# A change to a kernel

A Trainium2 kernel in raw Bass. Each change is traced through the code before it is run; then its result is given, and at the end why.

## The inputs

From the reference program:

~~~python
D_MODEL = 1024
BATCH = 1
SEQ = 256
DEPTH = 1
RET_HEADS = 4
RET_HEAD_DIM = D_MODEL // 2 // RET_HEADS
RET_WIDTH = RET_HEADS * RET_HEAD_DIM
RET_CHUNK = 128
DN_HEADS = 4
DN_HEAD_DIM = D_MODEL // 2 // DN_HEADS
DN_WIDTH = DN_HEADS * DN_HEAD_DIM
DN_CHUNK = 64
CONV_WIDTH = 4
ROPE_THETA = 10000.0
N_GROUPS = 4
EXPERTS_PER_GROUP = 8
N_EXPERTS = N_GROUPS * EXPERTS_PER_GROUP
TOP_K = 2
D_EXPERT = D_MODEL // 2
N_MOD = 6
NORM_EPS = 1e-6
IN_COLS = 4 * RET_WIDTH + 4 * DN_WIDTH + 2 * DN_HEADS
N_MIXERS = 4
EPS = 1e-6
POOL_WINDOWS = (2, 4, 8, 16)
POOL_GROUP = D_MODEL // len(POOL_WINDOWS)
S5_GROUP = 16
S5_GROUPS = D_MODEL // S5_GROUP
S5_STATE = 64
S5_DT_MIN = 1e-3
S5_DT_MAX = 1e-1
LRU_WIDTH = D_MODEL
LRU_BLOCKS = 4
LRU_BLOCK = LRU_WIDTH // LRU_BLOCKS
LRU_CONV = 4
LRU_C = 8.0
SB_HEADS = 16
SB_HEAD_DIM = D_MODEL // SB_HEADS
SB_Q_BLOCK = 128
FFN_HIDDEN = 2816
FFN_CONV = 3
_drawn_inputs = setup_inputs
def setup_inputs(seed=0):
    out = dict(first_inputs(seed))
    for name, value in second_inputs(seed + 1).items():
        if name != "x":
            out[name + "_2"] = value
    return out
def setup_inputs(seed=0):
    import zlib
    import numpy as np
    out = dict(_drawn_inputs(seed))
    spreads = {}
    factors = {'norm1_w': 3.449,
     'dn_norm_w': 4.595,
     'norm2_w': 3.37,
     'b_group': 23.52,
     'b_expert': 4.678,
     'final_norm_w': 102.77,
     'norm_mix_g_2': 74.585,
     'norm_ffn_g_2': 17.694,
     'pool_b_2': 123.33,
     'ffn_conv_b_2': 34.54}
    for name, (base, spread) in spreads.items():
        noise = np.random.default_rng([zlib.crc32(name.encode()), seed]).standard_normal(out[name].shape)
        drawn = base * np.exp(spread * noise) if base else spread * noise
        out[name] = __import__('jax').numpy.asarray(drawn.astype(out[name].dtype))
    for name, factor in factors.items():
        out[name] = (out[name] * factor).astype(out[name].dtype)
    return out
~~~

## The kernel

This version passes the check below. Parts that the changes do not touch are left out, as marked.

~~~python
from contextlib import ExitStack
import numpy as np
import concourse.bass as bass
from concourse import mybir
ALU = mybir.AluOpType
ACT = mybir.ActivationFunctionType
AX = mybir.AxisListType.X
F32 = mybir.dt.float32
F32R = mybir.dt.float32r
I32 = mybir.dt.int32
U32 = mybir.dt.uint32
R = 4
SLOTS = 64
NBLK = 256 // SLOTS
# ... lines 15 to 21 stand in the diff
    def __init__(self, sem):
        self.sem, self.n, self.at = sem, 0, {}
    def up(self, *name):
        self.n += 1
        if name:
            self.at[name] = self.n
        return self.sem, 1
    def now(self):
        return self.sem, self.n
    def of(self, *name):
        return self.sem, self.at[name]
class Banks:
    def __init__(self):
        self.turn, self.count, self.kept, self.at = 0, [0] * 8, set(), {}
# ... lines 36 to 40 left out
    def take(self, name, keep):
        while self.turn % 8 in self.kept:
            self.turn += 1
        b = self.turn % 8
        self.turn += 1
        self.count[b] += 1
        self.at[name] = (b, self.count[b])
        if keep:
            self.kept.add(b)
        return b, self.count[b]
class Slots:
    def __init__(self):
        self.count, self.at, self.before, self.inside = {}, {}, {}, {}
    def place(self, name, s, transfers=1):
        self.count[s] = self.count.get(s, 0) + transfers
        self.before[name] = self.inside.get(s)
        self.inside[s] = name
        self.at[name] = (s, self.count[s])
# ... lines 59 to 67 stand in the diff
        return self.bank_free[b], k
def weights_after(i):
    if i == MIDDLE - 1:
        return MIDDLE, MIDDLE + 1
    if i == NE - 2:
        return (NE - 1,)
    return (i + 2,) if i + 2 < NE - 1 and i != MIDDLE - 2 else ()
def constants():
    p = np.arange(128)
    out = {}
    out["ident"] = np.eye(128)
# ... lines 79 to 101 left out
    out["places"] = np.tile((np.arange(128) % SLOTS)[None], (128, 1))
# ... lines 103 to 115 left out
    return np.ascontiguousarray(np.concatenate(parts, axis=1), np.float32)
def layout():
    at, out = 0, {}
# ... lines 119 to 122 left out
def program(nc, I, out):
    where, n_const = layout()
    ctx = ExitStack()
    with ctx:
        def sb(name, shape, dt=F32):
            return ctx.enter_context(nc.sbuf_tensor(name, shape, dt))
        def sem(name):
            return ctx.enter_context(nc.semaphore(name))
# ... lines 131 to 133 left out
        vrow_r = sb("vrow_r", [128, 1024], F32R)
        with ExitStack() as room_w:
            ring = room_w.enter_context(nc.sbuf_tensor("ring", [128, R, 4096], F32))
        ring_r = sb("ring_r", [128, R, 4096], F32R)
        X = sb("X", [128, 2, 1024])
        with ExitStack() as room_g:
            gates = room_g.enter_context(nc.sbuf_tensor("gates", [128, 2, 1024], F32))
        gates_r = sb("gates_r", [128, 2, 1024], F32R)
        with ExitStack() as room_m:
            MX = room_m.enter_context(nc.sbuf_tensor("MX", [128, 2, 1024], F32))
# ... lines 144 to 150 stand in the diff
        def sa(name, shape):
            return room_a.enter_context(nc.sbuf_tensor(name, shape, F32))
        arena = sa("arena", [128, 3, 4096])
        proj = sa("proj", [128, 5, 2, 512])
# ... lines 155 to 157 left out
        with ExitStack() as room_h:
            hT = room_h.enter_context(nc.sbuf_tensor("hT", [128, 8, 256], F32))
# ... lines 160 to 162 left out
        stacks = sa("stacks", [128, 3, 128])
        WR = sa("WR", [128, 8, 36])
        room_a.close()
        AH, AL = (sb(k, [128, 22, 256], F32R) for k in ("act_h", "act_l"))
# ... lines 167 to 173 stand in the diff
        s_at = [0]
        def small(n):
            a = s_at[0]
            s_at[0] += n
# ... lines 178 to 180 left out
        def ws(*shape):
            n = int(np.prod(shape))
            a = w_at[0]
            w_at[0] += n
            assert w_at[0] <= 1024
            v = part_[:, :, :].rearrange("p a b -> p (a b)")[:, a:a + n]
            if len(shape) == 2:
                return v.rearrange("p (a b) -> p a b", a=shape[0])
            if len(shape) == 3:
                return v.rearrange("p (a b c) -> p a b c", a=shape[0], b=shape[1])
            return v
        def mid(ap, n=2):
            return ap.unsqueeze(1).to_broadcast([128, n, ap.shape[1]])
# ... lines 194 to 201 left out
        def tok(n):
            return slice(n * 128, (n + 1) * 128)
        ident, incl, strict, ones = cst("ident"), cst("incl"), cst("strict"), cst("ones")
# ... lines 205 to 233 left out
        modc = small(32).rearrange("p (a c) -> p a c", a=4)
# ... lines 235 to 238 left out
        ang, kk_, cs, sn = (small(128).rearrange("p (n f) -> p n f", n=2) for _ in range(4))
# ... lines 240 to 249 left out
            return cols[:, 12 * q + c:12 * q + c + 1]
        def mixed(n, side):
            return MX[:, n, 512 * side:512 * side + 512].rearrange(heads4, h=4)
# ... lines 253 to 259 stand in the diff
        lg = L[:, :, 0:4]
        gm, ohg, sc_g, m2_g = ws(2, 1), ws(2, 4), ws(2, 4), ws(2, 1)
        pr, es, es2 = ws(2, 4, 8), ws(2, 8), ws(2, 8)
        m1, oh1, sc_1, m2_1 = ws(2, 1), ws(2, 8), ws(2, 8), ws(2, 1)
        m2, oh2, sc_2, m2_2 = ws(2, 1), ws(2, 8), ws(2, 8), ws(2, 1)
        ohg4 = ohg.unsqueeze(3).to_broadcast([128, 2, 4, 8])
# ... lines 266 to 278 stand in the diff
        SL = [RQ[0:SLOTS, 2 * i:2 * i + 2, :].rearrange("p a b -> p (a b)") for i in range(2)]
        YG = RQ[:, 6:8, :].rearrange("p a b -> p (a b)")
        SPREAD = [RQr[:, 4 + i, :] for i in range(2)]
# ... lines 282 to 285 left out
        sv, both = small(2), small(4).rearrange("p (n q) -> p n q", n=2)
        pair_m = [small(2) for _ in range(2)]
        third = small(4).rearrange("p (n g) -> p n g", n=2)
        TH = MX[:, :, :].rearrange("p n (a t) -> p (n a) t", t=256)
# ... lines 290 to 296 left out
        mm, vd, ad, gd = (Tally(sem(n)) for n in ("matmuls_done", "vector_done", "scalar_done", "gpsimd_done"))
        bank_free = [sem(f"bank_free{b}") for b in range(8)]
        banks = Banks()
        slots = [ring[:, i, :] for i in range(R)] + [arena[:, i, :] for i in range(3)]
        slot_full = [sem(f"slot_full{s}") for s in range(R + 3)]
        half_full = [sem(f"half_full{s}") for s in range(R + 3)]
        units = Slots()
        HIGH = 3
# ... lines 305 to 313 left out
        def part_views(s):
            kind, i, half = parts[s]
            slot, cs = units.at[kind, i][0], slice(2048 * half, 2048 * half + 2048)
            high = ring_r[:, HIGH, 2048 * (s % 2):2048 * (s % 2) + 2048]
# ... lines 318 to 334 left out
        def filled_half(name):
            s, k = units.at[name]
            return half_full[s], 16 * (k - phase_a.get(s, 0))
# ... lines 338 to 346 stand in the diff
        chosen, places_ready, ffn_rows, split_ready, act_ready = (
            sem(n) for n in ("chosen", "places_ready", "ffn_rows", "split_ready", "act_ready"))
        silu_c, qkv_act, qk_squared, softplus_step, qk_exp, exp_decay, head_sq = (
            sem(n) for n in ("silu_c", "qkv_act", "qk_squared", "softplus_step", "qk_exp", "exp_decay", "head_sq"))
        gate_exp, second_sq, mix_rows, w_high, tap_ready, act_high = (
            sem(n) for n in ("gate_exp", "second_sq", "mix_rows", "w_high", "tap_ready", "act_high"))
        pow_ready, gate_rows, decay_ready, masked_ready, rotated, ret_rows, z_weighted, angles = (
# ... lines 354 to 362 stand in the diff
        first_sq, third_sq, weighted_half, pool_scaled = (sem(n) for n in ("first_sq", "third_sq", "weighted_half", "pool_scaled"))
        main = Route(sem, "", [(e, 0) for e in range(NE)], mm, bank_free, banks)
        more = Route(sem, "more_", [(e, blk) for e in range(NE) for blk in range(1, NBLK)],
                     Tally(sem("more_matmuls_done")), [sem(f"more_bank_free{b}") for b in range(8)], Banks())
        more_full, more_used = [sem(f"more_full{i}") for i in range(3)], {}
        more_vd = Tally(sem("more_vector_done"))
        more_places_ready, more_shares_ready = sem("more_places_ready"), sem("more_shares_ready")
        def tensor_program(pe):
            def take(*name, keep=False):
                b, k = banks.take(name, keep)
                if k > 1:
                    pe.wait_ge(bank_free[b], k - 1)
                return PS[b]
            def turn_over(n):
                b = banks.next()
                if banks.count[b]:
                    pe.wait_ge(bank_free[b], banks.count[b])
# ... lines 380 to 391 left out
            def four_chunks(ps, s, n, kind, first=False, final=False):
                half = parts[s][2]
                _, high, low = part_views(s)
# ... lines 395 to 417 left out
            def column_total(seg, half, ps=None):
# ... lines 419 to 423 left out
                i.then_inc(*mm.up("columns", seg, half))
# ... lines 425 to 429 left out
            pe.wait_ge(const_in, 16)
# ... lines 431 to 700 left out
            pe.wait_ge(chosen, 1)
            pe.matmul(ps[:, 0:32], strict, SM[:, 0, :], start=True, stop=True)
            pe.matmul(ps[:, 32:64], ones, SM[:, 0, :], start=True, stop=False)
            pe.matmul(ps[:, 32:64], strict, SM[:, 1, :], start=False, stop=True).then_inc(*mm.up("rank"))
            ps = take("sizes")
            pe.matmul(ps[:, 0:32], ones, SM[:, 0, :], start=True, stop=False)
            pe.matmul(ps[:, 0:32], ones, SM[:, 1, :], start=False, stop=True).then_inc(*mm.up("sizes"))
            def places():
                ps = take("places", 0)
                for i in range(4):
                    pe.wait_ge(places_ready, i + 1)
                    pe.matmul(ps[:, 0:NE], Q[i], flat[i // 2][:, i % 2, :], start=(i == 0),
                              stop=(i == 3)).then_inc(*mm.up("places", 0, i))
# ... lines 714 to 719 left out
            def more_lists(blk):
                for name, ready in (("places", more_places_ready), ("shares", more_shares_ready)):
                    b, k = more.banks.take((name, blk), False)
                    if k > 1:
                        pe.wait_ge(more.bank_free[b], k - 1)
                    for i in range(4):
                        pe.wait_ge(ready, 4 * (blk - 1) + i + 1)
                        pe.matmul(PS[b][:, 0:NE], Q[i], flat[i // 2][:, i % 2, :], start=(i == 0),
                                  stop=(i == 3)).then_inc(*more.mm.up(name, blk, i))
            def aside():
                ps = take("fcol")
                pe.transpose(ps[:, 0:96], stacks[0:96, 1, :], ident[0:96, 0:96])
                pe.transpose(ps[:, 96:192], stacks[0:96, 2, :], ident[0:96, 0:96]).then_inc(*mm.up("fcol"))
# ... lines 733 to 738 left out
            pe.wait_ge(overflow_known, 1)
            some = pe.value_load(flag_i[0:1, 0:1], min_val=0, max_val=1)
            with pe.If(some > 0):
                for b in range(8):
                    if b not in banks.kept:
                        pe.wait_ge(bank_free[b], banks.count[b])
# ... lines 745 to 748 left out
                for b in range(8):
                    if more.banks.count[b]:
                        pe.wait_ge(more.bank_free[b], more.banks.count[b])
            tensor_experts(pe, main, acc, MIDDLE, NE, None, None, None)
            turn_over(11)
            banks.kept.clear()
            tensor_last(pe, take, turn_over)
        def expert_weights(E, kind, i):
            if E is main:
                return unit((kind, i), 1024 if kind == "w2" else 512), filled_half((kind, i)), filled((kind, i))
            s = ("w1", "w3", "w2").index(kind)
            full = (more_full[s], 16 * (i + 1))
            return ring[:, s, :].rearrange("p (a b) -> p a b", b=1024 if kind == "w2" else 512), full, full
        def tensor_experts(pe, E, acc, low, high, aside, before_first, behind_first):
            def take(*name, keep=False):
                b, k = E.banks.take(name, keep)
# ... lines 765 to 800 stand in the diff
                        pe.wait_ge(*(half3 if k == 0 else full3))
                    t = pe.matmul(ps[64:64 + SLOTS, :], XTe[i % 2][:, k, :], u3[:, k, :], start=(k == 0), stop=(k == 7))
                    if k == 3:
                        t.then_inc(*E.mm.up("up_half", i))
                t.then_inc(*E.mm.up("up", i))
            def turn_h(i):
# ... lines 807 to 809 left out
                for c in range(4):
                    t = pe.transpose(ps[:, c * SLOTS:(c + 1) * SLOTS], src[:, c, :], ident[0:SLOTS, 0:SLOTS])
# ... lines 812 to 825 left out
            def combine(i):
                if not acc:
                    for n in range(2):
                        for j in range(2):
                            acc.append(take("x2", n, j, keep=True))
                            pe.matmul(acc[-1][:, :], ident, X[:, n, 512 * j:512 * j + 512], start=True, stop=False)
                pe.wait_ge(E.spread_ready, i + 1)
                pe.wait_ge(E.low_rows, 2 * i + 2)
                final = E is main and i == NE - 1
                for n in range(2):
                    for j in range(2):
                        t = pe.matmul(acc[2 * n + j][:, :], SPREAD[i % 2][:, tok(n)], YB[i % 2][:, j, :], start=False, stop=final)
                        if final:
# ... lines 839 to 852 stand in the diff
                    up(i + 1)
# ... lines 854 to 861 stand in the diff
                    combine(i - 1)
                down(i)
                if before_last:
# ... lines 865 to 868 left out
            combine(high - 1)
# ... lines 870 to 962 left out
        def vector_program(ve):
            pow_at = [0]
            def full(*name):
                ve.wait_ge(*mm.of(*name))
                return PS[banks.at[name][0]]
            def free(*name):
                return bank_free[banks.at[name][0]], 1
# ... lines 970 to 988 left out
            def lower(s):
                src, high, low = part_views(s)
# ... lines 991 to 999 left out
                ve.tensor_tensor(modc[:, s4, :], ps[:, :, 0], b_mod[:, seg, :], ALU.add).then_inc(*free("columns", seg))
# ... lines 1001 to 1080 left out
                ve.tensor_tensor(AT[:, n], v4(ps), BT[:, n], ALU.mult).then_inc(*free("at", n))
# ... lines 1082 to 1156 left out
            def mixed_low(n, g):
                ps = full("m_turned", n, g)
                ve.wait_ge(mixed_high, 2 * g + n + 1)
                ve.tensor_tensor(hTr[:, 4 * g:4 * g + 4, tok(n)], ps[:, :].rearrange("p (c t) -> p c t", c=4),
                                 row_high[g][:, :, tok(n)].bitcast(F32), ALU.subtract).then_inc(*free("m_turned", n, g))
# ... lines 1162 to 1164 left out
            for n in range(2):
# ... lines 1166 to 1171 left out
                ve.tensor_tensor(mixed(n, 1), OR[n], segment(4, n), ALU.mult).then_inc(dn_rows, 1)
# ... lines 1173 to 1177 left out
            ve.wait_ge(*drained("columns", 4))
# ... lines 1179 to 1181 left out
            ve.tensor_tensor(WRS, WR[:, :, :], modc[:, 3, :].unsqueeze(2).to_broadcast([128, 8, 36]), ALU.mult).then_inc(router_scaled, 1)
# ... lines 1183 to 1193 left out
            def copy_x1(n):
                ps = full("x1_turned", n, 1)
                ve.tensor_copy(hT[:, 4:8, tok(n)], ps[:, :].rearrange("p (c t) -> p c t", c=4)).then_inc(*free("x1_turned", n, 1))
# ... lines 1197 to 1208 left out
            def first_max(v, k, rev, m, oh, sc, m2_):
# ... lines 1210 to 1213 left out
                ve.tensor_tensor(sc, sc, mid(rev), ALU.mult).then_inc(*vd.up())
# ... lines 1215 to 1217 left out
                ve.tensor_tensor(oh, sc, bc(m2_, 2, k), ALU.is_equal).then_inc(*vd.up())
# ... lines 1219 to 1224 left out
            first_max(es, 8, cst("rev8"), m1, oh1, sc_1, m2_1)
            ve.scalar_tensor_tensor(es2, oh1, -3.0e38, es, ALU.mult, ALU.add).then_inc(*vd.up())
            ve.wait_ge(*vd.now())
            first_max(es2, 8, cst("rev8"), m2, oh2, sc_2, m2_2)
            for k, oh in enumerate((oh1, oh2)):
                ve.tensor_tensor(M[k], oh.unsqueeze(2).to_broadcast([128, 2, 4, 8]), ohg4, ALU.mult).then_inc(*vd.up())
# ... lines 1231 to 1263 stand in the diff
                ve.wait_ge(*vd.now())
                for i in range(4):
                    k, n = i // 2, i % 2
                    ve.wait_ge(*mm.of("places", 0, i))
                    ve.tensor_scalar(Q[i], cst("places"), slot[:, k, n:n + 1], gate[:, k, n:n + 1], ALU.is_equal,
                                     ALU.mult).then_inc(shares_ready, 1)
            def shares():
                ve.wait_ge(*mm.of("shares", 0, 3))
                ve.tensor_copy(of_block(gate_of, 0), PS[banks.at["shares", 0][0]][:, 0:NE]).then_inc(*free("shares", 0))
            def more_lists(blk):
                ve.wait_ge(*(more_vd.now() if blk > 1 else vd.now()))
                ve.tensor_scalar(slot, slot, -float(SLOTS), None, ALU.add).then_inc(*more_vd.up())
                ve.wait_ge(*more_vd.now())
                for i in range(4):
                    k, n = i // 2, i % 2
                    ve.wait_ge(*(more.mm.of("shares", blk - 1, i) if blk > 1 else mm.of("shares", 0, i)))
                    ve.tensor_scalar(Q[i], cst("places"), slot[:, k, n:n + 1], cst("ids")[:, i:i + 1], ALU.is_equal,
# ... lines 1281 to 1289 stand in the diff
                                     ALU.mult).then_inc(more_shares_ready, 1)
                ve.wait_ge(*more.mm.of("shares", blk, 3))
                b = more.banks.at["shares", blk][0]
                ve.tensor_copy(of_block(gate_of, blk), PS[b][:, 0:NE]).then_inc(more.bank_free[b], 1)
            def gate_values():
                ve.tensor_reduce(cnt, full("sizes")[:, 0:32], AX, ALU.max).then_inc(*free("sizes"))
                ve.wait_ge(*drained("sizes"))
                ve.tensor_scalar(flag_i[:, :], cnt, SLOTS + 0.5, None, ALU.is_gt).then_inc(overflow_known, 1)
# ... lines 1298 to 1310 left out
            def behind_first():
# ... lines 1312 to 1314 left out
                gate_total(11)
                ve.wait_ge(*drained("total", 10))
                ve.wait_ge(*drained("total", 11))
# ... lines 1318 to 1326 stand in the diff
                ve.tensor_tensor(v_pb, v_pb, v_psc, ALU.mult).then_inc(*vd.up("bias_scaled"))
            vector_experts(ve, main, 0, MIDDLE, aside, places, gate_values, behind_first)
            ve.wait_ge(overflow_known, 1)
            some = ve.value_load(flag_i[0:1, 0:1], min_val=0, max_val=1)
            with ve.If(some > 0):
                ve.wait_ge(*mm.of("combine", MIDDLE - 1))
                for blk in range(1, NBLK):
                    more_lists(blk)
                ve.wait_ge(*more.drained("shares", NBLK - 1))
                vector_experts(ve, more, 0, len(more.jobs), None, None, None, None)
# ... lines 1337 to 1372 stand in the diff
                if i > 1:
                    ve.wait_ge(*E.mm.of("turn_h", i - 2))
                ve.tensor_tensor(HD[i % 2], SL[i % 2], ps[64:64 + SLOTS, :], ALU.mult).then_inc(*free("up", i))
            def turn_h(i):
# ... lines 1377 to 1379 left out
                ve.tensor_copy(HTe[i % 2], ps[:, 0:4 * SLOTS].rearrange("p (c s) -> p c s", c=4)).then_inc(*free("turn_h", i))
            def gated_rows(i):
                col = NBLK * E.jobs[i][0] + E.jobs[i][1]
                if i > 1:
                    ve.wait_ge(*E.mm.of("combine", i - 2))
                ve.tensor_scalar(SPREAD[i % 2], rows, row_of[:, col:col + 1], None, ALU.is_equal).then_inc(E.spread_ready, 1)
# ... lines 1386 to 1388 left out
                ve.scalar_tensor_tensor(YG, ps[:, :], gate_of[:, col:col + 1], g2x, ALU.mult, ALU.mult).then_inc(*free("down", i))
            def low_part(i):
                for j in range(2):
                    own, other = slice(64 * j, 64 * j + 64), slice(64 - 64 * j, 128 - 64 * j)
                    ve.wait_ge(E.high_rows, 2 * i + j + 1)
# ... lines 1394 to 1415 stand in the diff
                if not (E is main and i == NE - 3):
                    low_part(i)
                if before_last:
# ... lines 1419 to 1427 left out
        def vector_last(ve, full, free, newton):
# ... lines 1429 to 1449 left out
            ve.wait_ge(finals_in, 48)
# ... lines 1451 to 1462 left out
            def base(n):
                ve.wait_ge(*vd.of("norms", n))
                ve.scalar_tensor_tensor(X[:, n, :], V[n], both[:, n, 0:1], v_pb, ALU.mult, ALU.add).then_inc(*vd.up("base", n))
# ... lines 1466 to 1469 left out
            def pooled(n, gg):
                gs = col_range(gg)
                ve.wait_ge(*vd.of("base", n))
                ve.tensor_tensor(X[:, n, gs], X[:, n, gs], full("pooled", n, gg)[:, :], ALU.add).then_inc(*free("pooled", n, gg))
# ... lines 1474 to 1509 left out
            def lower(h):
# ... lines 1511 to 1513 left out
                low = WL[:, h % 2, :].rearrange("p (c n) -> p c n", n=src.shape[2])
# ... lines 1515 to 1544 left out
        def scalar_program(ac):
            def full(*name):
                ac.wait_ge(*mm.of(*name))
                return PS[banks.at[name][0]]
            def free(*name):
                return bank_free[banks.at[name][0]], 1
# ... lines 1551 to 1580 left out
            for c in range(4):
                for n in range(2):
                    ac.activation(hT[:, c, tok(n)], full("x_turned", n, 0)[:, c * 128:(c + 1) * 128], ACT.Identity,
                                  scale=modc[:, 1, c:c + 1], bias=modc[:, 0, c:c + 1]).then_inc(
# ... lines 1585 to 1590 left out
            def higher(s):
                kind, i, _ = parts[s]
                src, high, _ = part_views(s)
# ... lines 1594 to 1691 left out
            def turn_mixed(n, g):
                ps = full("m_turned", n, g)
                ac.copy(row_high[g][:, :, tok(n)], ps[:, :].rearrange("p (c t) -> p c t", c=4)).then_inc(mixed_high, 1)
# ... lines 1695 to 1716 left out
            row_squares("x1_sq", 0, src=X[:, 0, :], junk=MX[:, 0, :], to=ss[:, 0:1])
            for n in range(2):
                ps = full("x1_turned", n, 0)
                ac.copy(hT[:, 0:4, tok(n)], ps[:, :].rearrange("p (c t) -> p c t", c=4)).then_inc(*free("x1_turned", n, 0))
            ac.wait_ge(x1_ready, 2)
# ... lines 1722 to 1735 stand in the diff
            ac.activation(e2, e2, ACT.Exp).then_inc(gate_exp, 1)
            def aside():
                ac.wait_ge(*vd.of("g2x"))
                ac.dma_start(v_ffn, I["norm_ffn_g_2"][0, :].partition_broadcast(128)).then_inc(ffn_gain_in, 16)
            scalar_experts(ac, main, 0, MIDDLE, aside)
            ac.wait_ge(overflow_known, 1)
            some = ac.value_load(flag_i[0:1, 0:1], min_val=0, max_val=1)
            with ac.If(some > 0):
                ac.wait_ge(*mm.of("combine", MIDDLE - 1))
                scalar_experts(ac, more, 0, len(more.jobs), None)
# ... lines 1746 to 1751 stand in the diff
                ps = PS[E.banks.at["up", i][0]]
                if i > 1:
# ... lines 1754 to 1773 stand in the diff
                if aside and i == 4:
                    aside()
        def scalar_last(ac, full, free, row_squares):
            def squares(n):
                ac.activation(MX[:, n, col_range(1)], full("x2", n, 1)[:, :], ACT.Square,
                              accum_out=ss[:, 2 * n + 1:2 * n + 2]).then_inc(first_sq, 1)
                ac.wait_ge(weighted_half, n + 1)
                ac.activation(MX[:, n, col_range(0)], full("x2", n, 0)[:, :], ACT.Square,
# ... lines 1782 to 1784 left out
                ac.activation(MX[:, n, :], V[n], ACT.Square, accum_out=sv[:, n:n + 1]).then_inc(second_sq, 1)
            def mix(n):
                ac.wait_ge(*vd.of("norms", n))
                ac.wait_ge(second_sq, n + 1)
                ac.activation(MX[:, n, :], V[n], ACT.Copy, scale=both[:, n, 1:2]).then_inc(mix_rows, 1)
            def high(h):
# ... lines 1791 to 1801 left out
            for c in range(1, 8, 2):
                ac.activation(hT[:, c, :], full("mix", c)[:, 0:256], ACT.Copy, scale=fcol[:, 176 + c:177 + c]).then_inc(*free("mix", c))
# ... lines 1804 to 1810 left out
            for n in range(2):
                for g in range(2):
                    ps = full("f_turned", n, g)
                    ac.copy(HH[:, 4 * g:4 * g + 4, tok(n)], ps[:, :].rearrange("p (c t) -> p c t", c=4)).then_inc(act_high, 1)
            def tap_first(h):
                for a in range(2):
# ... lines 1817 to 1820 left out
                    ac.activation(y, ps[:, 0:256], ACT.Identity, scale=ffn_tap(2, m), bias=ffn_tap(3, m)).then_inc(tap_ready, 1)
# ... lines 1822 to 1825 left out
            def act_top(h):
                ac.wait_ge(gated, h + 1)
# ... lines 1828 to 1846 left out
        def gpsimd_program(po):
# ... lines 1848 to 1874 left out
            def masked(level):
                for n in range(2):
# ... lines 1877 to 1882 left out
                    po.tensor_tensor(LT[level % 2][:, n], AT[:, n], mid(masks[:, level, :], 4), ALU.mult).then_inc(masked_ready, 1)
# ... lines 1884 to 1902 left out
            def weight_z(n):
                po.wait_ge(*drained("proj", 4, n))
                po.tensor_tensor(segment(4, n), segment(4, n), mid(dnw, 4), ALU.mult).then_inc(z_weighted, 1)
# ... lines 1906 to 1911 left out
            po.wait_ge(small_in, SMALL_LOADS)
            po.tensor_copy(posf, posi[:, :]).then_inc(*gd.up())
            po.wait_ge(consts2_in, 16)
            po.wait_ge(*gd.now())
            for n in range(2):
                po.tensor_scalar(ang[:, n, :], cst("freq"), posf[:, n:n + 1], None, ALU.mult).then_inc(*gd.up())
# ... lines 1918 to 1923 left out
            for cc in (C1, C2, C3):
                po.wait_ge(*gd.now())
                po.tensor_scalar(cs, kk_, -cc, None, ALU.mult).then_inc(*gd.up())
                po.wait_ge(*gd.now())
                po.tensor_tensor(ang, ang, cs, ALU.add).then_inc(*gd.up())
# ... lines 1929 to 1931 left out
            po.tensor_scalar(cs, cs, -1.0, float(np.pi / 2), ALU.mult, ALU.add).then_inc(angles, 1)
# ... lines 1933 to 1946 left out
            head_power(4, 1)
            row_power("x1_sq", 0, n=0)
            row_power("x1_sq", 1, n=1)
# ... lines 1950 to 1983 stand in the diff
            for n in range(2):
                po.wait_ge(*vd.of("means", n))
                root(tms[n][1][:, 0:2], pair_m[n])
# ... lines 1987 to 1989 left out
            for h in range(22):
# ... lines 1991 to 1993 left out
                po.tensor_tensor(y0, y0, y1, ALU.mult).then_inc(gated, 1)
        def sync_program(sp):
            def used(name):
                if name == ("high",):
                    return mm.of("wo", 1, 1)
                kind, i = name
# ... lines 2000 to 2008 left out
            def used_half(name):
                kind = name[0]
# ... lines 2011 to 2020 left out
            def small_load(dst, src):
                sp.dma_start(dst, src).then_inc(small_in, 16)
# ... lines 2023 to 2030 left out
            sp.wait_ge(stacks_in, 32)
# ... lines 2032 to 2041 left out
            sp.dma_start(AB[:, :, 0:8], w_in[:, :, 4096:4104]).then_inc(early_in, 16)
            sp.dma_start(alog, I["a_log"][0, :].partition_broadcast(128)).then_inc(early_in, 16)
            sp.dma_start(dtb, I["dt_bias"][0, :].partition_broadcast(128)).then_inc(early_in, 16)
            sp.dma_start(CB[:, :], I["consts"][:, 258:n_const]).then_inc(consts2_in, 16)
            small_load(dnw, I["dn_norm_w"][0, :].partition_broadcast(128))
            sp.dma_start(posi[:, :], I["positions"].rearrange("b (n p) -> p (b n)", p=128),
                         allow_slow_non_contiguous=True).then_inc(small_in, 16)
# ... lines 2049 to 2075 left out
            def expert(kind, e):
# ... lines 2077 to 2106 left out
            some = sp.value_load(flag_i[0:1, 0:1], min_val=0, max_val=1)
            with sp.If(some > 0):
                sp.wait_ge(*mm.of("down", MIDDLE - 1))
                N = len(more.jobs)
                def load_more(s, i):
                    kind = ("w1", "w3", "w2")[s]
# ... lines 2113 to 2203 left out
~~~

## The check

Each version is built for the chip and then run in the instruction-level simulator with its race detector on. The run must end, and the outputs must be finite and agree with the reference within bounds. A version can fail by a data race, a semaphore race, a deadlock, NaN or inf, wrong values, a read of memory that it has not written, or a refusal by the build. The simulator fills memory that was never written with NaN and refuses most reads of bytes that still belong to an earlier tile. The race detector takes semaphore waits and drains, with what follows from them, as order. Queue order serves between TensorE's matmuls and transposes, except in the row-tile case below; on another engine it does not order a compute instruction's write after an earlier compute instruction's read, whatever the distance. It also counts as data races, when nothing orders them, two engines on one PSUM bank and 32-partition quadrant, reads included; two matmuls from different row tiles of one tiling mode into one bank and quadrant; and two Pool instructions in which different Q7 cores both read or both write the same 16 partitions, the cores being counted from each operand's start partition. A wait on an engine's compute instruction covers its earlier compute instructions. Most reads of SBUF or PSUM bytes last written under another tensor's name are refused, padding included.

## Change 1, to the kernel above

~~~diff
--- before.py
+++ after.py
@@ -15,7 +15,6 @@
 NE = 32
 SPARE = 9999.0
 MIDDLE = NE // 2
-DIRECT = 2
 SMALL_LOADS = 12 * 16
 WINDOWS = (2, 4, 8, 16)
 class Tally:
@@ -59,9 +58,9 @@
 class Route:
     def __init__(self, sem, p, jobs, done, bank_free, banks):
         self.p, self.jobs = p, jobs
-        self.mm, self.gathered = done, [sem(f"{p}gathered{i}") for i in range(4)]
+        self.mm = done
         self.high_rows, self.low_rows, self.spread_ready = (sem(p + n) for n in ("high_rows", "low_rows", "spread_ready"))
-        self.xt_ready, self.silu_done = sem(p + "xt_ready"), sem(p + "silu_done")
+        self.picked, self.silu_done = sem(p + "picked"), sem(p + "silu_done")
         self.bank_free, self.banks = bank_free, banks
     def drained(self, *name):
         b, k = self.banks.at[name]
@@ -144,7 +143,6 @@
         MXr = sb("MX_r", [128, 2, 1024], F32R)
         S = sb("S", [128, 3250])
         posi = sb("posi", [128, 2], I32)
-        idx = sb("idx", [128, 128], U32)
         row_of, gate_of = sb("row_of", [128, 128]), sb("gate_of", [128, 128])
         flag_i = sb("flag_i", [128, 1], I32)
         room_a = ctx.enter_context(ExitStack())
@@ -167,7 +165,6 @@
         WH, WL = (sb(k, [128, 2, 2048], F32R) for k in ("w_h", "w_l"))
         HH, HL = (sb(k, [128, 8, 256], F32R) for k in ("h_h", "h_l"))
         PS = [ctx.enter_context(nc.psum_tensor(f"ps{i}", [128, 512], F32)) for i in range(8)]
-        xs = nc.dram_tensor("rows_scratch", (256, 1024), F32, kind="Internal").ap()
         def cst(name):
             a, n = where[name]
             return C[:, a:a + n] if a < 258 else CB[:, a - 258:a - 258 + n]
@@ -253,7 +250,7 @@
         def segment(seg, n):
             return proj[:, seg, n, :].rearrange(heads4, h=4)
         WRS = S[:, angles_at:angles_at + 288].rearrange("p (c n) -> p c n", c=8)
-        pick = hT[:, 4:6, :].rearrange("p a b -> p (a b)")[:, 0:DIRECT * 128].rearrange("p (n e s) -> p n e s", e=DIRECT, n=2)
+        pick = hT[:, 4:6, :].rearrange("p a b -> p (a b)")[:, 0:4 * SLOTS].rearrange("p (n e s) -> p n e s", e=2, n=2)
         v_ffn, v_fin, v_psc, v_pb = gates[:, 1, :], room, gates[:, 0, :], vrow[:, :]
         flat_p = proj[:, :, :, :].rearrange("p a b c -> p (a b c)")
         L = ws(2, 36)
@@ -266,13 +263,14 @@
         M = [ws(2, 4, 8), ws(2, 4, 8)]
         flat = [m.rearrange("p n g e -> p n (g e)") for m in M]
         SM, slot, cnt = ws(2, 32), ws(2, 2), ws(1)
-        pps = [ws(2, 32), ws(2, 32)]
+        pps, place_of = [ws(2, 32), ws(2, 32)], ws(2, 32)
         Q = [KT[:, i, :] for i in range(4)]
         gate = small(4).rearrange("p (k n) -> p k n", k=2)
         eg, zs, e2, den = ws(2, 4), ws(2, 1), ws(2, 1), ws(2, 1)
         fcol = small(192)
         rows = cst("masks")[:, 128:384]
-        XG = [flat_p[64 * (i // 2):64 * (i // 2) + SLOTS, 1024 * (i % 2):1024 * (i % 2) + 1024] for i in range(4)]
+        XR = flat_p[:, 0:2048].rearrange("p (n d) -> p n d", n=2)
+        XT2 = flat_p[:, 2048:3072].rearrange("p (e c s) -> p e c s", e=2, c=8)
         XTe = [flat_p[:, 2048 + 512 * i:2560 + 512 * i].rearrange("p (c s) -> p c s", c=8) for i in range(2)]
         HD = [flat_p[0:SLOTS, 3072 + 512 * i:3584 + 512 * i] for i in range(2)]
         HTe = [flat_p[:, 4096 + 256 * i:4352 + 256 * i].rearrange("p (c s) -> p c s", c=4) for i in range(2)]
@@ -338,9 +336,9 @@
         def drained(*name):
             b, k = banks.at[name]
             return bank_free[b], k
-        (const_in, stacks_in, mods_in, consts2_in, x_in, early_in, small_in, rows_stored, finals_in, ffn_gain_in,
+        (const_in, stacks_in, mods_in, consts2_in, x_in, early_in, small_in, finals_in, ffn_gain_in,
          stored) = (sem(n) for n in ("const_in", "stacks_in", "mods_in", "consts2_in", "x_in", "early_in", "small_in",
-                                     "rows_stored", "finals_in", "ffn_gain_in", "stored"))
+                                     "finals_in", "ffn_gain_in", "stored"))
         ada_half = sem("ada_half")
         crep_ready, rows_ready, qk_ready, vn_ready, dn_rows, x1_ready = (
             sem(n) for n in ("crep_ready", "rows_ready", "qk_ready", "vn_ready", "dn_rows", "x1_ready"))
@@ -354,9 +352,7 @@
             sem(n) for n in ("pow_ready", "gate_rows", "decay_ready", "masked_ready", "rotated", "ret_rows",
                              "z_weighted", "angles"))
         ab_zeroed, chunk_ready_a, chunk_ready_v = sem("ab_zeroed"), sem("chunk_ready_a"), sem("chunk_ready_v")
-        zeroed, rows_made, gated = (sem(n) for n in ("zeroed", "rows_made", "gated"))
-        router_scaled, h2_rows, picked, direct_scaled, direct_ready = (
-            sem(n) for n in ("router_scaled", "h2_rows", "picked", "direct_scaled", "direct_ready"))
+        rows_made, gated, router_scaled, h2_rows = (sem(n) for n in ("rows_made", "gated", "router_scaled", "h2_rows"))
         overflow_known, shares_ready = sem("overflow_known"), sem("shares_ready")
         split_high, split_low, rows_high, rows_low, mixed_high, gate2_in = (
             sem(n) for n in ("split_high", "split_low", "rows_high", "rows_low", "mixed_high", "gate2_in"))
@@ -765,36 +761,25 @@
                 if k > 1:
                     pe.wait_ge(E.bank_free[b], k - 1)
                 return PS[b]
-            def direct_rows():
-                pe.wait_ge(h2_rows, 2)
-                pe.wait_ge(picked, 2)
+            def picks(p):
+                if E is main and p == 0:
+                    pe.wait_ge(h2_rows, 2)
+                pe.wait_ge(E.picked, 2 * p + 2)
                 for g in range(2):
-                    ps = take("direct", g)
+                    ps = take("pick", p, g)
                     for c in range(4 * g, 4 * g + 4):
                         o = 128 * (c % 4)
                         for n in range(2):
-                            t = pe.matmul(ps[:, o:o + 128], MX[:, n, c * 128:(c + 1) * 128],
+                            t = pe.matmul(ps[:, o:o + 128], XR[:, n, c * 128:(c + 1) * 128],
                                           pick[:, n, :, :].rearrange("p e s -> p (e s)"), start=(n == 0), stop=(n == 1))
-                    t.then_inc(*mm.up("direct", g))
-            def turn_x(i):
-                ps = take("turn_x", i)
-                src = XG[i % 4].rearrange("s (c p) -> s c p", c=8)
-                r0 = 64 * (i % 4 // 2)
-                pe.wait_ge(E.gathered[i % 4], 16 * (i // 4 + 1 - (1 if E is main and i % 4 < DIRECT else 0)))
-                for c in range(8):
-                    t = pe.transpose(ps[:, c * SLOTS:(c + 1) * SLOTS], src[:, c, :], ident[r0:r0 + SLOTS, r0:r0 + SLOTS])
-                t.then_inc(*E.mm.up("turn_x", i))
+                    t.then_inc(*E.mm.up("pick", p, g))
             def up(i):
                 u1, half1, full1 = expert_weights(E, "w1", i)
                 u3, half3, full3 = expert_weights(E, "w3", i)
                 ps = take("up", i)
-                direct = E is main and i < DIRECT
-                if not direct:
-                    pe.wait_ge(E.xt_ready, i + 1 - (DIRECT if E is main else 0))
                 for k in range(8):
-                    if direct and k % 4 == 0:
-                        pe.wait_ge(direct_ready, 2 * i + k // 4 + 1)
                     if k % 4 == 0:
+                        pe.wait_ge(*E.drained("pick", i // 2, k // 4))
                         pe.wait_ge(*(half1 if k == 0 else full1))
                     pe.matmul(ps[0:SLOTS, :], XTe[i % 2][:, k, :], u1[:, k, :], start=(k == 0), stop=(k == 7))
                     if k % 4 == 0:
@@ -839,14 +824,10 @@
                             t.then_inc(*mm.up("x2", n, j))
                 if not final:
                     t.then_inc(*E.mm.up("combine", i))
+            picks(low // 2)
             if before_first:
-                direct_rows()
                 before_first()
-            else:
-                turn_x(low)
             up(low)
-            if not before_first:
-                turn_x(low + 1)
             for i in range(low, high):
                 before_last = E is main and i == NE - 2
                 if i + 1 < high and not before_last:
@@ -854,8 +835,8 @@
                 if E is main and i == NE - 1:
                     combine(i - 1)
                 turn_h(i)
-                if i + 2 < high:
-                    turn_x(i + 2)
+                if i % 2 == 0 and i + 2 < high:
+                    picks(i // 2 + 1)
                 if behind_first and i == low:
                     behind_first()
                 if i > low and not (E is main and i >= NE - 2):
@@ -1231,33 +1212,26 @@
             ve.wait_ge(*vd.now())
             ve.tensor_tensor(SM, flat[0], flat[1], ALU.add).then_inc(chosen, 1)
             rank = full("rank")[:, 0:64].rearrange("p (n c) -> p n c", n=2)
-            first_places = cst("places")[:, 0:SLOTS].unsqueeze(1).to_broadcast([128, DIRECT, SLOTS])
-            for n in range(2):
-                ve.tensor_tensor(pick[:, n, :, :], first_places, rank[:, n, 0:DIRECT].unsqueeze(2).to_broadcast([128, DIRECT, SLOTS]),
-                                 ALU.is_equal).then_inc(*vd.up())
+            ve.wait_ge(chosen, 1)
+            ve.scalar_tensor_tensor(place_of, rank, -SPARE, SM, ALU.add, ALU.mult).then_inc(*vd.up("place_of"))
             ve.wait_ge(*vd.now())
-            ve.wait_ge(chosen, 1)
-            for n in range(2):
-                ve.tensor_tensor(pick[:, n, :, :], pick[:, n, :, :], SM[:, n, 0:DIRECT].unsqueeze(2).to_broadcast([128, DIRECT, SLOTS]),
-                                 ALU.mult).then_inc(picked, 1)
+            for i in range(2):
+                vector_pick(ve, main, i)
             ve.tensor_tensor(pps[0], flat[0], rank, ALU.mult).then_inc(*vd.up())
             ve.tensor_tensor(pps[1], flat[1], rank, ALU.mult).then_inc(*free("rank"))
             ve.wait_ge(*vd.now())
             ve.tensor_reduce(slot[:, 0, :], pps[0], AX, ALU.add).then_inc(*vd.up())
             ve.wait_ge(*drained("rank"))
             ve.tensor_reduce(slot[:, 1, :], pps[1], AX, ALU.add).then_inc(*vd.up())
-            def places(between):
+            def places():
                 ve.wait_ge(*vd.now())
                 for i in range(4):
                     k, n = i // 2, i % 2
                     ve.tensor_scalar(Q[i], cst("places"), slot[:, k, n:n + 1], cst("ids")[:, i:i + 1], ALU.is_equal,
                                      ALU.mult).then_inc(places_ready, 1)
-                between()
                 ve.wait_ge(*mm.of("places", 0, 3))
                 ps = PS[banks.at["places", 0][0]]
-                for to in (idx, row_of):
-                    i = ve.tensor_scalar(of_block(to, 0), ps[:, 0:NE], SPARE, None, ALU.add)
-                i.then_inc(*free("places", 0))
+                ve.tensor_scalar(of_block(row_of, 0), ps[:, 0:NE], SPARE, None, ALU.add).then_inc(*free("places", 0))
             def of_block(to, blk):
                 return to[:, :].rearrange("p (e b) -> p e b", b=NBLK)[:, :, blk]
             def share_masks():
@@ -1281,9 +1255,7 @@
                                      ALU.mult).then_inc(more_places_ready, 1)
                 ve.wait_ge(*more.mm.of("places", blk, 3))
                 b = more.banks.at["places", blk][0]
-                for to in (idx, row_of):
-                    i = ve.tensor_scalar(of_block(to, blk), PS[b][:, 0:NE], SPARE, None, ALU.add)
-                i.then_inc(more.bank_free[b], 1)
+                ve.tensor_scalar(of_block(row_of, blk), PS[b][:, 0:NE], SPARE, None, ALU.add).then_inc(more.bank_free[b], 1)
                 for i in range(4):
                     k, n = i // 2, i % 2
                     ve.tensor_scalar(Q[i], cst("places"), slot[:, k, n:n + 1], gate[:, k, n:n + 1], ALU.is_equal,
@@ -1318,9 +1290,7 @@
                 for i in range(2):
                     ve.tensor_copy(g2x[64 * i:64 * i + 64, :], gates[64 * i:64 * i + 64, 1, 512 * i:512 * i + 512]).then_inc(*vd.up("g2x"))
                 ve.wait_ge(*vd.of("g2x"))
-                ve.wait_ge(zeroed, 1)
                 ve.wait_ge(rows_made, 4)
-                ve.wait_ge(rows_stored, 32)
             def aside():
                 ve.tensor_copy(fcol, full("fcol")[:, 0:192]).then_inc(*free("fcol"))
                 ve.wait_ge(finals_in, 48)
@@ -1337,36 +1307,19 @@
                 ve.wait_ge(*more.mm.now())
             vector_experts(ve, main, MIDDLE, NE, None, None, None, None)
             vector_last(ve, full, free, newton)
+        def vector_pick(ve, E, i):
+            expert, blk = E.jobs[i]
+            if i > 1:
+                ve.wait_ge(*E.mm.of("pick", i // 2 - 1, 1))
+            ve.scalar_tensor_tensor(pick[:, :, i % 2, :], place_of[:, :, expert:expert + 1].to_broadcast([128, 2, SLOTS]),
+                                    SPARE - SLOTS * blk, mid(cst("places")[:, 0:SLOTS]), ALU.add,
+                                    ALU.is_equal).then_inc(E.picked, 1)
         def vector_experts(ve, E, first, end, aside, places, gate_values, behind_first):
             def full(*name):
                 ve.wait_ge(*E.mm.of(*name))
                 return PS[E.banks.at[name][0]]
             def free(*name):
                 return E.bank_free[E.banks.at[name][0]], 1
-            def turn_x(i):
-                ps = full("turn_x", i)
-                if i > 1:
-                    ve.wait_ge(*E.mm.of("up", i - 2))
-                ve.tensor_tensor(XTe[i % 2], ps[:, :].rearrange("p (c s) -> p c s", c=8),
-                                 modc[:, 3, :].unsqueeze(2).to_broadcast([128, 8, SLOTS]), ALU.mult).then_inc(*free("turn_x", i))
-                ve.wait_ge(*E.drained("turn_x", i))
-                ve.tensor_tensor(XTe[i % 2], XTe[i % 2], modc[:, 2, :].unsqueeze(2).to_broadcast([128, 8, SLOTS]),
-                                 ALU.add).then_inc(E.xt_ready, 1)
-            def direct_rows():
-                for i in range(DIRECT):
-                    for g in range(2):
-                        cs = slice(4 * g, 4 * g + 4)
-                        rows_of = full("direct", g)[:, :].rearrange("p (c e s) -> p c e s", c=4, e=DIRECT)[:, :, i, :]
-                        t = ve.tensor_tensor(XTe[i][:, cs, :], rows_of, modc[:, 3, cs].unsqueeze(2).to_broadcast([128, 4, SLOTS]),
-                                             ALU.mult)
-                        if i == DIRECT - 1:
-                            t.then_inc(*free("direct", g))
-                            ve.wait_ge(*main.drained("direct", g))
-                        else:
-                            t.then_inc(direct_scaled, 1)
-                            ve.wait_ge(direct_scaled, 2 * i + g + 1)
-                        ve.tensor_tensor(XTe[i][:, cs, :], XTe[i][:, cs, :], modc[:, 2, cs].unsqueeze(2).to_broadcast([128, 4, SLOTS]),
-                                         ALU.add).then_inc(direct_ready, 1)
             def up(i):
                 ps = full("up", i)
                 ve.wait_ge(E.silu_done, i + 1)
@@ -1394,22 +1347,22 @@
                     ve.tensor_tensor(YB[i % 2][other, j, :], YG[own, :], YB[i % 2][own, j, :].bitcast(F32),
                                      ALU.subtract).then_inc(E.low_rows, 1)
             if E is main and first == 0:
-                places(direct_rows)
+                places()
                 gate_values()
-                up(first)
             else:
-                turn_x(first)
-                up(first)
-                turn_x(first + 1)
+                vector_pick(ve, E, first)
+                vector_pick(ve, E, first + 1)
+            up(first)
             for i in range(first, end):
                 before_last = E is main and i == NE - 2
+                if i % 2 == 0 and i + 2 < end:
+                    vector_pick(ve, E, i + 2)
+                    vector_pick(ve, E, i + 3)
                 if i + 1 < end and not before_last:
                     up(i + 1)
                 turn_h(i)
                 if before_last:
                     low_part(i - 1)
-                if i + 2 < end:
-                    turn_x(i + 2)
                 if behind_first and i == first:
                     behind_first()
                 gated_rows(i)
@@ -1722,14 +1675,14 @@
             row_squares("x1_sq", 1, src=X[:, 1, :], junk=MX[:, 1, :], to=ss[:, 1:2])
             ac.wait_ge(*vd.of("rr"))
             for n in range(2):
-                ac.activation(MX[:, n, :].rearrange("t (c p) -> t c p", c=8), X[:, n, :].rearrange("t (p c) -> t c p", c=8),
+                ac.activation(XR[:, n, :].rearrange("t (c p) -> t c p", c=8), X[:, n, :].rearrange("t (p c) -> t c p", c=8),
                               ACT.Copy, scale=rr[:, n:n + 1]).then_inc(h2_rows, 1)
-                ac.wait_ge(h2_rows, n + 1)
-                ac.dma_start(xs[tok(n), :], MX[:, n, :]).then_inc(rows_stored, 16)
             ac.dma_start(gates[:, 1, :], I["b_ada"][0, 5120:6144].partition_broadcast(128)).then_inc(gate2_in, 16)
             ac.dma_start(v_fin, I["final_norm_w"].partition_broadcast(128)).then_inc(finals_in, 16)
             ac.dma_start(v_psc, I["pool_scale_2"][0, :].partition_broadcast(128)).then_inc(finals_in, 16)
             ac.dma_start(v_pb, I["pool_b_2"][0, :].partition_broadcast(128)).then_inc(finals_in, 16)
+            ac.wait_ge(*drained("columns", 3))
+            scalar_rows(ac, main, 0)
             ac.wait_ge(*vd.of("eg"))
             ac.activation(eg, eg, ACT.Exp).then_inc(gate_exp, 1)
             ac.wait_ge(*vd.of("e2"))
@@ -1746,6 +1699,15 @@
                 ac.wait_ge(*more.mm.now())
             scalar_experts(ac, main, MIDDLE, NE, None)
             scalar_last(ac, full, free, row_squares)
+        def scalar_rows(ac, E, p):
+            for c in range(8):
+                if c % 4 == 0:
+                    ac.wait_ge(*E.mm.of("pick", p, c // 4))
+                b = E.banks.at["pick", p, c // 4][0]
+                i = ac.activation(XT2[:, :, c, :], PS[b][:, 128 * (c % 4):128 * (c % 4) + 128].rearrange("p (e s) -> p e s", e=2),
+                                  ACT.Identity, scale=modc[:, 3, c:c + 1], bias=modc[:, 2, c:c + 1])
+                if c % 4 == 3:
+                    i.then_inc(E.bank_free[b], 1)
         def scalar_experts(ac, E, first, end, aside):
             def up(i):
                 ac.wait_ge(*E.mm.of("up", i))
@@ -1754,20 +1716,21 @@
                     ac.wait_ge(*E.drained("up", i - 2))
                 ac.activation(SL[i % 2], ps[0:SLOTS, :], ACT.Silu).then_inc(E.silu_done, 1)
             def high(i):
-                if E is main and i == 0:
-                    ac.wait_ge(rows_stored, 32)
-                    ac.wait_ge(*mm.of("direct", 1))
                 if i > 1:
                     ac.wait_ge(*E.mm.of("combine", i - 2))
                 ac.wait_ge(*E.drained("down", i))
                 for j in range(2):
                     own = slice(64 * j, 64 * j + 64)
                     ac.copy(YB[i % 2][own, j, :], YG[own, :]).then_inc(E.high_rows, 1)
+            if E is not main or first:
+                scalar_rows(ac, E, first // 2)
             up(first)
             for i in range(first, end):
                 before_last = E is main and i == NE - 2
                 if i + 1 < end and not before_last:
                     up(i + 1)
+                if i % 2 == 0 and i + 2 < end:
+                    scalar_rows(ac, E, i // 2 + 1)
                 high(i)
                 if before_last:
                     up(i + 1)
@@ -1950,34 +1913,7 @@
             po.wait_ge(*mm.of("x1_turned", 1, 1))
             for j in range(4):
                 po.tensor_scalar(rows[:, 64 * j:64 * j + 64], cst("places")[:, 0:64], 64.0 * j, None, ALU.add).then_inc(rows_made, 1)
-            po.wait_ge(dn_rows, 2)
-            po.memset(flat_p[:, 0:1024], 0.0)
-            po.memset(flat_p[:, 1024:2048], 0.0).then_inc(zeroed, 1)
-            gpsimd_gathers(po, main, 0, MIDDLE)
-            po.wait_ge(overflow_known, 1)
-            some = po.value_load(flag_i[0:1, 0:1], min_val=0, max_val=1)
-            with po.If(some > 0):
-                po.wait_ge(*mm.of("turn_x", MIDDLE - 1))
-                gpsimd_gathers(po, more, 0, len(more.jobs))
-                po.wait_ge(*more.mm.now())
-            gpsimd_gathers(po, main, MIDDLE, NE)
             gpsimd_last(po)
-        def gpsimd_gathers(po, E, first, end):
-            if E is more:
-                po.wait_ge(*more.drained("places", NBLK - 1))
-            elif first == 0:
-                po.wait_ge(*drained("places", 0))
-                po.wait_ge(rows_stored, 32)
-                po.wait_ge(zeroed, 1)
-            for i in range(first, end):
-                direct = DIRECT if E is main else 0
-                if i < direct:
-                    continue
-                col = E.jobs[i][0] * NBLK + E.jobs[i][1]
-                if i > direct + 3:
-                    po.wait_ge(*E.mm.of("turn_x", i - 4))
-                po.indirect_dma_start(XG[i % 4], None, xs, bass.IndirectOffsetOnAxis(ap=idx[0:SLOTS, col:col + 1], axis=0),
-                                      bounds_check=255, oob_is_err=False).then_inc(E.gathered[i % 4], 16)
         def gpsimd_last(po):
             def root(y, m):
                 po.tensor_tensor(y, m, half.to_broadcast([128, m.shape[1]]), ALU.pow).then_inc(pow_ready, 1)
~~~

### Trace

1. Hunks in order.
- `DIRECT`, `gathered`, `xt_ready`, `idx`, `xs`, `rows_stored`, `zeroed` and the `direct_*` semaphores go. `picked` becomes one semaphore per Route.
- `pick` keeps 256 columns of `hT[:, 4:6]`. `place_of` is new in `ws`. `XR` is `flat_p[:, 0:2048]` and `XT2` is `flat_p[:, 2048:3072]`.
- TensorE: `picks(p)` replaces `direct_rows` and `turn_x`, and `up` waits on `drained("pick", ...)`.
- VectorE: `place_of`, `vector_pick`; one `row_of` write per list; the `turn_x` arithmetic goes.
- ScalarE: rows go to `XR` instead of `MX`; `scalar_rows` writes `XT2`.
- GpSimd: the memsets, the gathers and its `If` go.

2. Space and shapes. `ws` asserts at most 1024. The printed requests are: L 72, group part 20, `pr/es/es2` 96, two firsts 72, M 128, `SM/slot/cnt` 69, `pps` 128, `place_of` 64, `eg/zs/e2/den` 14, in all 663. `XT2` index e*512 + c*64 + s equals `XTe[e][:, c, s]`, so `up` reads the same bytes under the same name. `idx` is removed, so SBUF use falls.

3. Are the picks numerically right? `place_of = (rank - 9999) * SM` gives rank - 9999 for a chosen expert and 0 otherwise. `vector_pick` adds 9999 - 64*blk and compares with 0..63. For blk 0: rank 5 gives 5, a match; rank 70 gives 70, no match; unchosen gives 9999, no match. For blk 2: rank 130 gives 2; unchosen gives 9871. All values are small integers, exact in fp32. The operand shapes are [128,2,64] on both inputs and the output, and all start at partition 0. The `place_of` instruction has one PSUM input, `rank`, and one SBUF input, which the Trainium skill's PSUM page allows VectorE.

4. Order around `place_of`. `SM` is written with `chosen`, and `ve.wait_ge(chosen, 1)` precedes the read. `full("rank")` waits for the matmul. `ve.wait_ge(*vd.now())` precedes the first two picks. The rank bank is freed by `pps[1]`, a later VectorE instruction, which covers the read.

5. Is `pick` overwritten while TensorE reads it? Experts 2 and 3 wait `pick` (0,1); experts 16 and 17 wait (7,1); 30 and 31 wait (14,1). The increment is on the last matmul of group 1. For `more`, jobs 0 and 1 have no such wait, but VectorE has waited `mm.of("combine", MIDDLE - 1)`, after main pick 7 on the in-order TensorE. On return VectorE waits `more.mm.now()`. Counts: `picks(p)` asks 2p+2: 2 at p=0, 4 at p=1, 32 at p=15, matching one increment per expert. The 96 `more` jobs pair evenly.

6. `XR`. ScalarE writes it after `vd.of("rr")`; it is proj segments 0 and 1. The removed GpSimd memset of these bytes waited only `dn_rows` 2; `rr` needs the x1 rows, later in VectorE's program than the `dn_rows` increments, so their readers are covered. All 2048 columns are written: n=0 and n=1, 1024 each. TensorE waits `h2_rows` 2 before the first pick. `HD` (3072 up) and `HTe` (4096 up) do not touch it, so it survives to `picks(15)` at i=28.

7. `XT2` has a single pair buffer. Can `scalar_rows(1)` overwrite rows that `up(0)` or `up(1)` reads? ScalarE at i=0 runs `up(1)` first, which waits `mm.of("up", 1)`, the last matmul; then the rows. At i=2 it has waited up 3. At 16, `scalar_rows(8)` follows `up(15)` at i=14. At i=30 no rows follow, since 32 is not below the end. In the other direction, `up(i)` waits `drained("pick", i//2, 0)` before k=0 and group 1 before k=4; the freeing activation is the last of its four and covers the others.

8. Scale and bias. ScalarE waits `drained("columns", 3)`, while VectorE's `WRS` waits columns 4 before using `modc[:, 3]`. Is the scale unordered? `scalar_rows(0)` also waits the pick matmul, which waits `picked`, a VectorE increment after that wait. The scale column is ordered through this chain, and likewise the shift column by the printed wait.

9. Pick matmuls. Four column ranges share one bank, each `start` at n=0 and `stop` at n=1, finished before the next range starts. The skill's PSUM page says `first_mm` clears bits over the bank, not data, so completed ranges stay. Eight ranges of 128 columns fill two banks.

10. Deadlock at the start. TensorE runs `picks(0)` before `places`. VectorE issues `picked` before `places()`, without needing TensorE beyond rank. ScalarE runs `scalar_rows(0)` before the `eg` exponential; a VectorE wait on `gate_exp` ahead of the picks would close a cycle. No printed line from `chosen` to the picks holds one; lines 1219 to 1224 and `gate_values`' tail are left out. Group choice and expert choice need logits only, and the exponentials serve gate shares.

11. Deadlock in steady state, with four accumulator banks kept and four rotating. Takes for even i: up(i+1), turn(i), pk0, pk1, down(i), up(i+2), turn(i+1), down(i+1). pk0 reuses turn(i-1), pk1 reuses down(i-1), both freed in VectorE's previous iteration. down(i) reuses up(i+1), freed after silu. turn(i+1) and down(i+1) reuse pk0 and pk1, freed by `scalar_rows`, which ScalarE runs before `high(i)`. VectorE's two picks at i need only the preceding pair's matmuls. At MIDDLE: pk0, pk1, up16, up17, then turn16 reuses pk0, freed by `scalar_rows(8)`. No cycle appears.

12. Removed waits. `rows_stored` and the `direct` wait in `high(0)` protected `MX`; the rows no longer go there. ScalarE's own junk squares into `MX` are covered by `rr`. The removed `h2_rows` waits before the `gates`, `v_fin` and `vrow` DMAs separated only activations that touch `X` and `XR`; earlier work is covered by `rr`. GpSimd now reaches `gpsimd_last` sooner, but its first `root` there waits `vd.of("means", n)`, and the `more` path counts on `more_vd`.

13. Lifetimes of `place_of` and `pick` now reach i=28. Whether an unseen line reuses those bytes cannot be told; no printed line writes them.

14. Forecast: no fault follows from the printed lines. The riskiest new access is ScalarE's rewrite of `XT2`, closed by `ac.wait_ge(*E.mm.of("up", i))` for the odd expert before `scalar_rows`. The remaining doubt is the longer life of `pick` and `place_of`. The version is expected to pass.

Verdict before the run: it passes the check (chance of passing: 79 in 100).

### Result

The version passed the check. It also gave the right result on a Trainium2 chip.

## Why change 1 passed

A near version failed with a data race:

~~~text
PsumBankConflict: PSUM bank conflict (core 0): Activation READ(ps2) and the earlier PE WRITE(ps2) both use PSUM bank 2, partitions 0-31, and nothing orders them: the earlier instruction is PE instruction #988 and engine Activation is only synchronized with PE instructions through #982.
Prior Instruction I-1361 :  PE Matmult out=[dt.float32@ps2_set+384:[[512, 128], [1, 128]]] in=[dt.float32@hT_set+1152:[[2048, 128], [1, 128]], dt.float32@proj_set+1408:[[5120, 128], [1, 128]]] start_tensor_calc=False stop_tensor_calc=True tile_size=(128, 128) tile_position=(0, 0)  update:S[matmuls_done]++1
[cut]
~~~

From that version to this one:

~~~diff
--- before.py
+++ after.py
@@ -773,5 +773,5 @@
                             t = pe.matmul(ps[:, o:o + 128], XR[:, n, c * 128:(c + 1) * 128],
                                           pick[:, n, :, :].rearrange("p e s -> p (e s)"), start=(n == 0), stop=(n == 1))
-                        t.then_inc(*E.mm.up("pick", p, c))
+                    t.then_inc(*E.mm.up("pick", p, g))
             def up(i):
                 u1, half1, full1 = expert_weights(E, "w1", i)
@@ -1311,5 +1311,5 @@
             expert, blk = E.jobs[i]
             if i > 1:
-                ve.wait_ge(*E.mm.of("pick", i // 2 - 1, 7))
+                ve.wait_ge(*E.mm.of("pick", i // 2 - 1, 1))
             ve.scalar_tensor_tensor(pick[:, :, i % 2, :], place_of[:, :, expert:expert + 1].to_broadcast([128, 2, SLOTS]),
                                     SPARE - SLOTS * blk, mid(cst("places")[:, 0:SLOTS]), ALU.add,
@@ -1702,5 +1702,6 @@
         def scalar_rows(ac, E, p):
             for c in range(8):
-                ac.wait_ge(*E.mm.of("pick", p, c))
+                if c % 4 == 0:
+                    ac.wait_ge(*E.mm.of("pick", p, c // 4))
                 b = E.banks.at["pick", p, c // 4][0]
                 i = ac.activation(XT2[:, :, c, :], PS[b][:, 128 * (c % 4):128 * (c % 4) + 128].rearrange("p (e s) -> p e s", e=2),
~~~

In `picks`, four 128-column ranges share one PSUM bank, and `scalar_rows` reads that bank range by range. The place most easily broken is a ScalarE read while TensorE still writes a later range of the same bank. The task's checker rules count two engines on one bank and 32-partition quadrant as a race when nothing orders them, and the Trainium skill's PSUM page says such a collision raises a hardware error even at disjoint columns.

Here `t.then_inc(*E.mm.up("pick", p, g))` stands after the loop over c, and `ac.wait_ge(*E.mm.of("pick", p, c // 4))` therefore covers all eight matmuls of the bank.

The near version incremented per c and waited per c. Its message names an Activation read of ps2 against PE #988, with ScalarE synchronized only through #982. #988 writes `ps2_set+384` from `proj_set+1408`, which is 1024 + 384: n = 1, c = 3. Six instructions earlier is likely c = 0, n = 1, so ScalarE had likely waited only for the first range. The later refill of the bank is held by `take`'s wait on `bank_free`, which `scalar_rows` increments at c % 4 == 3.

The trace in hindsight. Step 5 names the fact that decided it, the increment on a group's last matmul. The `drained("pick", ...)` waits of step 7 order TensorE's `up` behind ScalarE, not ScalarE's reads behind the pick matmuls; no step asked whether ScalarE reads a bank that TensorE is still filling.

Step 6 says the memset "waited only `dn_rows` 2": GpSimd had also waited `mm.of("x1_turned", 1, 1)` before it. Step 13 says "no printed line writes them": `copy_x1` writes `hT[:, 4:8]` before the picks, and `scalar_last` writes `hT[:, c, :]` after the experts. That write falls outside the lifetime that the step asks about, so only the step's wording is too wide.

Steps 10 and 13 rested on left-out lines; the pass settles both doubts for this run. The overflow path through `more` is not shown to have run.

To carry over. When several matmul ranges share a PSUM bank and 32-partition quadrant, another engine drains them range by range, and nothing else orders its reads against the later matmuls, check that its first wait covers the last matmul into that bank and quadrant, not only the range it reads.
